# A change to a kernel

A Trainium2 kernel in raw Bass. Each change is traced through the code before it is run; then its result is given, and at the end why.

## The inputs

From the reference program:

~~~python
D_MODEL = 1024
BATCH = 1
SEQ = 512
DEPTH = 2
N_A_LAYERS = DEPTH // 2
N_B_LAYERS = DEPTH - N_A_LAYERS
NORM_EPS = 1e-6
RWKV_HEAD = 64
RWKV_HEADS = D_MODEL // RWKV_HEAD
DECAY_LORA = max(32, int(round(1.8 * (D_MODEL ** 0.5) / 32)) * 32)
AAA_LORA = max(32, int(round(1.8 * (D_MODEL ** 0.5) / 32)) * 32)
GATE_LORA = max(32, int(round(0.6 * (D_MODEL ** 0.8) / 32)) * 32)
GN_EPS = RWKV_HEAD * 1e-5
N_SHIFT_MIX = 6
DIL_PATTERNS = ((128, 1), (512, 4), (2048, 16))
N_DIL_GROUPS = len(DIL_PATTERNS)
DIL_HEADS = 8
DIL_HEAD_DIM = 64
Q_WIDTH = N_DIL_GROUPS * DIL_HEADS * DIL_HEAD_DIM
ATTN_OUT_WIDTH = DIL_HEADS * DIL_HEAD_DIM
N_EXPERT_GROUPS = 4
EXPERTS_PER_GROUP = 4
N_EXPERTS = N_EXPERT_GROUPS * EXPERTS_PER_GROUP
TOP_K_INNER = 2
EXPERT_HIDDEN = D_MODEL // 2
kernel_name = "yoco_rwkv7_dilated_hmoe"
~~~

The reference program's inputs, by name, type and shape:

~~~text
x: float32 [1, 512, 1024]
norm_mix_g: float32 [2, 1024]
norm_ffn_g: float32 [2, 1024]
rwkv_mu: float32 [1, 6, 1024]
rwkv_w_r: float32 [1, 1024, 1024]
rwkv_w_k: float32 [1, 1024, 1024]
rwkv_w_v: float32 [1, 1024, 1024]
rwkv_w0: float32 [1, 1024]
rwkv_w1: float32 [1, 1024, 64]
rwkv_w2: float32 [1, 64, 1024]
rwkv_a0: float32 [1, 1024]
rwkv_a1: float32 [1, 1024, 64]
rwkv_a2: float32 [1, 64, 1024]
rwkv_g1: float32 [1, 1024, 160]
rwkv_g2: float32 [1, 160, 1024]
rwkv_k_k: float32 [1, 1024]
rwkv_k_a: float32 [1, 1024]
rwkv_r_k: float32 [1, 16, 64]
rwkv_ln_w: float32 [1, 1024]
rwkv_ln_b: float32 [1, 1024]
rwkv_w_o: float32 [1, 1024, 1024]
kv_norm_g: float32 [1024]
w_kv: float32 [1024, 3072]
attn_w_q: float32 [1, 1024, 1536]
attn_w_o: float32 [1, 512, 1024]
moe_w_grp: float32 [2, 1024, 4]
moe_b_grp: float32 [2, 4]
moe_w_exp: float32 [2, 1024, 16]
moe_b_exp: float32 [2, 16]
moe_w_gate: float32 [2, 16, 1024, 512]
moe_w_up: float32 [2, 16, 1024, 512]
moe_w_down: float32 [2, 16, 512, 1024]
final_norm_g: float32 [1024]
~~~

## The kernel

This version passes the check below. Parts that the changes do not touch are left out, as marked.

~~~python
import concourse.bass as bass
from concourse import mybir
from contextlib import ExitStack
fp32 = mybir.dt.float32
i32 = mybir.dt.int32
fp32r = mybir.dt.float32r
ALU = mybir.AluOpType
ACT = mybir.ActivationFunctionType
AX = mybir.AxisListType
P = 128
T = 512
D = 1024
J = T // P
KT = D // P
HD = 64
H = D // HD
LORA = 64
GLORA = 160
# ... lines 19 to 24 stand in the diff
MU, W0, A0, KK_, KA_, RK_, GMIX, GFFN, GKV = 0, 48, 56, 64, 72, 80, 88, 104, 120
class Chain:
    def __init__(self, eng, sem):
        self.eng, self.sem, self.base, self.n = eng, sem, 0, 0
    def inc(self, ins):
        ins.then_inc(self.sem, 1)
        self.n += 1
        return ins
    def wait(self):
        self.eng.wait_ge(self.sem, self.base + self.n)
# ... lines 35 to 38 left out
        self.before, self.per = self.base + self.n, per
# ... lines 40 to 43 left out
def square_tile(nc, act, g, j, junk, done):
    if j:
        act.wait_ge(done, j)
    nc.scalar.activation(junk, g["h"][:, j, :], ACT.Square, accum_out=g["ss"][:, j:j + 1]).then_inc(done, 1)
def router_load(sp, g, io, layer):
    router_gain(sp, g, io, layer)
    router_weights(sp, g, io, layer)
def router_gain(sp, g, io, layer):
    sp.dma_start(g["gain"][:, :], io["norm_ffn_g"][layer:layer + 1, :].to_broadcast([P, D])).then_inc(g["moe_in"], 16)
def router_weights(sp, g, io, layer):
    rows = lambda x: io[x][layer].rearrange("(k p) n -> p k n", p=P)
    sp.dma_start(g["wr"][:, :, 0:4], rows("moe_w_grp")).then_inc(g["moe_in"], 16)
# ... lines 56 to 61 stand in the diff
        self.nc, self.stage, self.sems = nc, stage + "_", []
        self.callback(self.clear)
    def clear(self):
        if self.sems:
            self.nc.clear_and_free_semaphores(self.sems)
# ... lines 67 to 72 stand in the diff
        self.sems.append(self.nc.alloc_semaphore(self.stage + name))
        return self.sems[-1]
def constants(nc, pool, g, sem):
    ch = Chain(pool, sem)
# ... lines 77 to 80 left out
        ch.link(nc.gpsimd.affine_select(out=m, in_=m, compare_op=op, fill=fill, base=base,
                                        pattern=[[step, m.shape[1]]], channel_multiplier=per_partition))
# ... lines 83 to 86 left out
    ch.link(nc.gpsimd.tensor_copy(g["quarters"][:, :], g["ident"][:, 0:20]))
    for c in range(32, P, 32):
        ch.link(nc.gpsimd.tensor_tensor(g["quarters"][:, :], g["quarters"][:, :], g["ident"][:, c:c + 20], ALU.add))
    for rows, base in ((P, C), (C, 0)):
# ... lines 91 to 94 left out
    for i in range(2):
        ch.link(nc.gpsimd.tensor_copy(g["ident2"][HD * i:HD * i + HD, :], g["ident"][HD * i:HD * i + HD, HD * i:HD * i + HD]))
# ... lines 97 to 103 stand in the diff
    ch.link(nc.gpsimd.tensor_copy(g["iota"], g["ints"][:, 0:P]))
    return ch.n
def rwkv_project(nc, io, g, rw):
    with Scope(nc, "project") as s:
        xT, n, e1 = rw["xT"], rw["n"], rw["e1"]
# ... lines 109 to 111 left out
        xhi, xlo = (s.sb(x, [P, KT, T], fp32r) for x in ["xhi", "xlo"])
        hf = g["h"][:, :, :].rearrange("p a b -> p (a b)")
        raw = [hf[:, 2048 * i:2048 * i + 2048].rearrange("p (k n) -> p k n", k=4) for i in range(2)]
# ... lines 115 to 117 left out
        ss = s.sb("ss", [P, J])
        rstd = s.sb("rstd", [P, J])
# ... lines 120 to 131 left out
        xhat = kf.rearrange("p (j d) -> p j d", j=J)
# ... lines 133 to 139 left out
        hid = rf[:, 2048:2048 + T]
        gout = flat(n).rearrange("p (j d) -> p j d", j=J)
        vout = rf.rearrange("p (j d) -> p j d", j=J)
        bank = g["bank"]
        x_in = [s.sem(f"x_in{j}") for j in range(J)]
        par_in, lora_g, lora_wa = map(s.sem, ["par_in", "lora_g", "lora_wa"])
        piece_in = [s.sem(f"piece_in{i}") for i in range(2)]
        part_ok, temp_ok, xh_ok, xl_ok, hi_ok, lo_ok, piece_used = map(s.sem, ["part_ok", "temp_ok", "xh_ok", "xl_ok", "hi_ok", "lo_ok", "piece_used"])
        sumsq, rms, rstd_ok, xhat_ok, root_in = map(s.sem, ["sumsq", "rms", "rstd_ok", "xhat_ok", "root_in"])
        par_tr, par_ok, rest_ok, tr, ev_t, zero_ok = map(s.sem, ["par_tr", "par_ok", "rest_ok", "tr", "ev_t", "zero_ok"])
# ... lines 150 to 153 left out
        ROW = {"g": 5, "w": 1, "a": 4, "k": 2, "v": 3, "r": 0}
# ... lines 155 to 272 left out
            nc.tensor.transpose(bank[7][:, 0:P], parrow[:, :], g["ident"][:, :]).then_inc(par_tr, 1)
# ... lines 274 to 277 left out
                    ins = nc.tensor.transpose(bank[kt][:, P * j:P * j + P], xhat[:, j, P * kt:P * kt + P], g["ident"][:, :])
# ... lines 279 to 584 left out
def rwkv_chunks(nc, io, g, rw):
    GP = 4
    with Scope(nc, "chunks") as s:
        r, k, w, a, n, e1, e2, tmp = (rw[x] for x in ["r", "k", "w", "a", "n", "e1", "e2", "tmp"])
# ... lines 589 to 600 left out
        sv, zb, low = (s.sb(x, [P, KT, HD]) for x in ["sv", "zb", "low"])
        bank = g["bank"]
        PER = {"setup": 1, "ar_ok": 3, "bk_ok": 4, "q0_ok": 4,
               "sc_done": 4, "n_done": 1, "sq_done": 5, "pow_done": 6,
               "zv_done": 1, "zs_done": 1, "u_done": 1, "carry_done": 2, "rec_done": 2,
               "mk_ok": 8, "la_ok": 8, "n_ok": 2, "q_ok": 15, "s_ok": 4,
               "sq_ok": 10, "nt_a": 4, "nt_d": 4, "z_ok": 2, "u_ok": 4, "y_ok": 2,
# ... lines 608 to 614 stand in the diff
        two = lambda rd: slice(2 * rd, 2 * rd + 2)
        cols = lambda m, width, at=0: slice(at + width * (m % GP), at + width * (m % GP) + width)
# ... lines 617 to 624 left out
        def wait(eng, name, c, k):
            if c * PER[name] + k > 0:
                eng.wait_ge(sem[name], c * PER[name] + k)
        def inc(ins, name):
            return ins.then_inc(sem[name], 16 if "_in" in name else 1)
        first = lambda x, i: rw[x][:, :, P * i:P * i + P]
        Z = [first("w", 0), first("w", 1), first("a", 0), first("a", 1)]
        VT, GT = [first("r", 0), first("r", 1)], [first("k", 0), first("k", 1)]
        lnw, lnb, sq, first_flat = first("n", 0), first("n", 1), first("e2", 0), first("e2", 1)
# ... lines 634 to 637 left out
        product_bank = lambda j, x: bank[2 * (j % 2) + x]
        mu, var = s.sb("mu", [P, J, H]), s.sb("var", [P, J, H])
# ... lines 640 to 651 stand in the diff
# ... lines 652 to 681 left out
            for c in range(NC + 2):
                if c < NC:
                    if c >= 2:
                        wait(sp, "rec_done", c - 2, 2)
# ... lines 686 to 696 stand in the diff
# ... lines 697 to 699 left out
                if c == 7:
                    for kt in range(4, KT):
# ... lines 702 to 711 stand in the diff
            every = slice(0, KT)
            inc(nc.gpsimd.memset(sv[:, :, :], 0.0), "setup")
            def keys(c):
                at = slice(c * C, c * C + C)
                if c >= 3:
                    wait(pool, "rec_done", c - 3, 2)
# ... lines 718 to 755 left out
            for c in range(NC):
# ... lines 757 to 760 left out
                if c == 0:
                    expert_constants(nc, pool, g, late_ok)
# ... lines 763 to 768 stand in the diff
                inc(nc.scalar.activation(dst, src, ACT.Copy), name)
            def four(b, at=0):
# ... lines 771 to 816 left out
            for c in range(NC + 1):
# ... lines 818 to 840 left out
                if c < NC:
# ... lines 842 to 850 left out
                    else:
# ... lines 852 to 866 stand in the diff
            def first_keys():
                at = slice(0, C)
# ... lines 869 to 926 left out
# ... lines 927 to 937 stand in the diff
# ... lines 938 to 977 left out
# ... lines 978 to 992 stand in the diff
            def scores(c, rd):
# ... lines 994 to 1114 left out
                    ins = nc.tensor.transpose(turned_bank(j, kt // 4)[:, P * (kt % 4):P * (kt % 4) + P], Z[j][:, kt, :], g["ident"][:, :])
                    if kt % 4 == 3:
                        inc(ins, "turn_done")
            def product(j, steps=range(2 * KT)):
                if 0 in steps:
                    wait(pe, "zt_a", j, 1)
                    wait(pe, "zt_d", j, 1)
                    if j >= 2:
                        wait(pe, "h_ok", j - 2, 2)
                    elif j == 0:
                        wait(pe, "wo_in", 1, 0)
                        wait(pe, "q_ok", NC - 1, 15)
                        wait(pe, "nt_a", NC - 1, 4)
                        wait(pe, "nt_d", NC - 1, 4)
                    else:
                        wait(pe, "sq_ok", NC - 1, 10)
                for i in steps:
                    x, kt = i // KT, i % KT
                    ins = mm(product_bank(j, x)[:, :], zT(kt, j), wo(kt)[:, 2 * x:2 * x + 2, :], start=kt == 0, stop=kt == KT - 1)
                    if kt == KT - 1:
                        inc(ins, "o_done")
# ... lines 1136 to 1187 left out
            product(0, range(8, 16))
            turn(2)
# ... lines 1190 to 1197 stand in the diff
    FH = D // 2
# ... lines 1199 to 1208 stand in the diff
        xhi = [s.sb(f"xhi{i}", [P, KT, P], fp32r) for i in range(2)]
        xlo = [s.sb(f"xlo{i}", [P, KT, P], fp32r) for i in range(2)]
        sg = s.sb("sg", [P, FH])
        hid = s.sb("hid", [P, FH])
# ... lines 1213 to 1222 stand in the diff
        rank = s.sb("rank", [P, J, NE])
# ... lines 1224 to 1233 left out
        slot = s.sb("slot", [P, NE * J])
# ... lines 1235 to 1237 left out
        outcol = s.sb("outcol", [P, 1], i32)
# ... lines 1239 to 1246 stand in the diff
        comb_ok, turn, pe_turn, xg_zero, out_ok = map(s.sem, ["comb_ok", "turn", "pe_turn", "xg_zero", "out_ok"])
        root_in, out_done, stored = map(s.sem, ["root_in", "out_done", "stored"])
        pick_ok, pick_done, pick_T, last_mm, last_ok, late_ok = map(s.sem, ["pick_ok", "pick_done", "pick_T", "last_mm", "last_ok", "late_ok"])
# ... lines 1250 to 1253 left out
        side = lambda b: slice(64 * b, 64 * b + 64)
        def loop_sems(tag):
# ... lines 1256 to 1262 stand in the diff
        block = s.enter_context(nc.Block())
        xnT2 = xnT[:, :, :].rearrange("p a b -> p (a b)").rearrange("p (j d) -> p j d", j=J)
        hot_in = lambda w: w[:, 0:2 * J * P].rearrange("p (k j r) -> p k j r", k=2, j=J)
        hot, late = hot_in(wlo[3]), [None] + [hot_in(wlo[b]) for b in range(J - 1)]
        par_in = g["moe_in"]
        PAR = 80 * (layer + 1)
# ... lines 1269 to 1279 left out
        def load_piece(sp, m, n, slot, kind, e, half):
            sp.wait_ge(m["split_ok"], n + 1)
            w = io["moe_w_" + kind][layer, bass.ds(e, 1), :, :]
            w = w[:, :, 512 * half:512 * half + 512] if kind == "down" else w[:, 512 * half:512 * half + 512, :]
# ... lines 1284 to 1290 stand in the diff
            dve.wait_ge(m["hi_ok"], n + 2)
            nc.vector.tensor_tensor(wlo[slot % SPLITS][:, :], raw[slot % 6][:, :], whi[slot % SPLITS][:, :].bitcast(fp32), ALU.subtract).then_inc(m["split_ok"], 1)
        def product(pe, m, n, slot, b, hi, lo, k0, begin, end):
            pe.wait_ge(m["split_ok"], n + 7)
            wh, wl = (w[slot % SPLITS][:, :].rearrange("p (k n) -> p k n", k=4) for w in (whi, wlo))
            for k in range(4):
                nc.tensor.matmul(bank[b][:, :], hi[:, k0 + k, :], wh[:, k, :], start=begin and k == 0, stop=False)
                nc.tensor.matmul(bank[b][:, :], hi[:, k0 + k, :], wl[:, k, :], start=False, stop=False)
                ins = nc.tensor.matmul(bank[b][:, :], lo[:, k0 + k, :], wh[:, k, :], start=False, stop=end and k == 3)
            ins.then_inc(m["piece_used"], 1)
# ... lines 1301 to 1306 left out
                    ins = nc.tensor.transpose(bank[b][:, 64 * kt:64 * kt + 64], xg[side(b), P * kt:P * kt + P], g["ident"][side(b), side(b)])
# ... lines 1308 to 1314 left out
                    ins = nc.tensor.transpose(bank[4 + 3 * b][:, 64 * kt:64 * kt + 64], hid[side(b), P * kt:P * kt + P], g["ident"][side(b), side(b)])
# ... lines 1316 to 1387 left out
            return eng.If(longest > P)
# ... lines 1389 to 1396 stand in the diff
            rounds(sp, load_round)
            for half in range(2):
# ... lines 1399 to 1405 stand in the diff
                sp.wait_ge(main["split_ok"], 6 + 6 * NE)
# ... lines 1407 to 1416 left out
        def _(pool):
# ... lines 1418 to 1421 left out
            nc.gpsimd.tensor_copy(slot[:, :], outidx[:, :]).then_inc(slot_ok, 1)
            pool.wait_ge(ms_ok, 1)
            for k in range(2):
                chosen = v64[1 + k][:, :, :, :].rearrange("p j g e -> p j (g e)")
                nc.gpsimd.tensor_tensor(mtok[:, k, :, 0:NE], chosen, g["tokrow"][:, :].rearrange("p (j x) -> p j x", x=1).to_broadcast([P, J, NE]),
                                        ALU.mult).then_inc(mtok_ok, 1)
# ... lines 1428 to 1434 stand in the diff
                pool.wait_ge(m["col_ok"], c + 2)
# ... lines 1436 to 1472 left out
                outputs(NE * T)
# ... lines 1474 to 1485 stand in the diff
            nc.scalar.activation(v4[5][:, :], v4[5][:, :], ACT.Exp).then_inc(e2_ok, 1)
# ... lines 1487 to 1529 left out
            for j in range(J):
                act.wait_ge(last_ok, 2 * j + 2)
                square_tile(nc, act, g, j, raw[0][:, 0:D], squared)
                if result is not None:
                    act.wait_ge(squared, j + 1)
                    act.wait_ge(root_in, 1)
                    nc.scalar.activation(ss[:, j:j + 1], g["ss"][:, j:j + 1], ACT.Sqrt, scale=1.0 / D, bias=g["eps"][:, 0:1]).then_inc(rms, 1)
# ... lines 1537 to 1551 stand in the diff
            el = lg[:, :, NG:].rearrange("p j (g e) -> p j g e", g=NG)
# ... lines 1553 to 1562 stand in the diff
# ... lines 1563 to 1688 left out
# ... lines 1689 to 1695 stand in the diff
# ... lines 1696 to 1709 left out
                for j in range(J):
                    combine(j, near, 2, late_ok)
# ... lines 1712 to 1744 stand in the diff
# ... lines 1745 to 1770 left out
                        ins = nc.tensor.transpose(bank[0][:, P * j:P * j + P], picks[:, j, :], g["ident"][:, :])
# ... lines 1772 to 1799 left out
def attention(nc, io, g):
    h, bank = g["h"], g["bank"]
    G, AH = 3, 8
    W = AH * HD
    SCALE = HD ** -0.5
    FAR = -1.0e30
    with Scope(nc, "attn") as s:
# ... lines 1807 to 1820 stand in the diff
        near, stat = s.sb("near", [P, J, 2, AH]), s.sb("stat", [P, J, 2, AH])
# ... lines 1822 to 1824 left out
# ... lines 1825 to 1830 stand in the diff
            s.sem, ["pool_order", "mask_ok", "res_mm", "m2_ok", "s_done", "sm_ok", "max_ok", "p_ok", "t_done", "pt_ok", "o_done", "o_ev"])
        order, own_ok, stat_ok, d_ok, e_ok, faded, l_ok, inv_ok, scaled, far_done, weighed, merged, otr, out_done, h_ok = map(
            s.sem, ["order", "own_ok", "stat_ok", "d_ok", "e_ok", "faded", "l_ok", "inv_ok", "scaled", "far_done", "weighed", "merged", "otr", "out_done", "h_ok"])
        piece_in = [s.sem(f"piece_in{i}") for i in range(2)]
        hi_ok, lo_ok, piece_used, oh_ok, ol_ok = map(s.sem, ["hi_ok", "lo_ok", "piece_used", "oh_ok", "ol_ok"])
        first_in, hi0_ok, lo0_ok, root_in = map(s.sem, ["first_in", "hi0_ok", "lo0_ok", "root_in"])
        units = [(0, hh, jp) for jp in range(J // 2) for hh in range(AH)] + [(gi, hh, None) for gi in (1, 2) for hh in range(AH)]
        NU = len(units)
# ... lines 1839 to 1841 left out
        pieces = [(gi, kind, kh) for gi in range(G) for kind in range(3) for kh in range(2)]
# ... lines 1843 to 1877 left out
        def split_lo(dve, n):
            dve.wait_ge(hi_ok, n)
            for k in range(4):
# ... lines 1881 to 1889 stand in the diff
# ... lines 1890 to 1921 left out
        def _(sp):
            for n in range(NP + 2):
# ... lines 1924 to 1933 left out
# ... lines 1934 to 1940 stand in the diff
# ... lines 1941 to 1994 left out
        def _(act):
# ... lines 1996 to 2023 left out
            for sl in range(NPROJ // 4):
                for kh in range(2):
                    for i in range(4):
# ... lines 2027 to 2029 left out
                        if kh == 1 and u % 2 == 0:
# ... lines 2031 to 2033 left out
                            ins.then_inc(ev_a, 1)
# ... lines 2035 to 2038 left out
            for b in range(4):
# ... lines 2040 to 2048 stand in the diff
            dve.wait_ge(rms, 1)
            V.reciprocal(rstd[:, :], ss[:, :]).then_inc(rstd_ok, 1)
            dve.wait_ge(rstd_ok, 1)
            for j in range(J):
                V.tensor_scalar(xhat[:, j, :], h[:, j, :], rstd[:, j:j + 1], None, ALU.mult).then_inc(xhat_ok, 1)
# ... lines 2054 to 2150 left out
            for u in range(2 * J):
# ... lines 2152 to 2157 stand in the diff
                pe.wait_ge(xhat_ok, j + 1)
                for kt in range(KT):
                    ins = nc.tensor.transpose(bank[kt][:, P * j:P * j + P], xhat[:, j, P * kt:P * kt + P], g["ident"][:, :])
                    if j == J - 1:
                        ins.then_inc(tr, 1)
# ... lines 2163 to 2182 left out
                    ins = nc.tensor.transpose(bank[6][:, P * i:P * i + P], pr[u % 2][:, P * i:P * i + P], g["ident"][:, :])
# ... lines 2184 to 2218 left out
                    ins = nc.tensor.transpose(bank[b][:, P * j:P * j + P], oacc[:, j, P * b:P * b + P], g["ident"][:, :])
                ins.then_inc(otr, 1)
            def product(u, kts):
                half, j = u // J, u % J
                for kt in kts:
                    pe.wait_ge(ol_ok, kt + 1)
                    ins = three_passes(out_bank(u)[:, :], [v[:, kt, P * j:P * j + P] for v in (oh, ol)], [v[half][:, kt, :] for v in (whi, wlo)], kt == 0, kt == W // P - 1)
                if W // P - 1 in kts:
                    ins.then_inc(out_done, 1)
# ... lines 2228 to 2287 left out
            product(3, range(0, 3))
# ... lines 2289 to 2296 stand in the diff
    with top:
        g = {
            "ident": top.sb("ident", [P, P]), "par": top.sb("par", [P, P]), "eps": top.sb("eps", [P, 3]),
            "blockones": top.sb("blockones", [P, P]), "chmask": top.sb("chmask", [P, P]), "upper": top.sb("upper", [P, P]), "late": top.sb("late", [P, 4 * P]), "h": top.sb("h", [P, J, D]),
            "ident2": top.sb("ident2", [P, C]), "down4": top.sb("down4", [P, 4]), "base16": top.sb("base16", [P, 16]), "tokrow": top.sb("tokrow", [P, J]), "ints": top.sb("ints", [P, P], i32), "lowmask": top.sb("lowmask", [P, C]), "bonus": top.sb("bonus", [P, J, H]), "ss": top.sb("ss", [P, J]),
            "gain": top.sb("gain", [P, D]), "br": top.sb("br", [P, 20]), "quarters": top.sb("quarters", [P, 20]),
            "moe_in": top.sem("moe_in"),
# ... lines 2304 to 2309 stand in the diff
        io["g_dram"] = nc.dram_tensor("g_dram", [T, D], fp32).ap()
        for i in range(2):
            io[f"xn_dram{i}"] = nc.dram_tensor(f"xn_dram{i}", [T, D], fp32).ap()
        io["out_dram"] = nc.dram_tensor("out_dram", [16 * T, D], fp32).ap()
        io["y_dram"] = nc.dram_tensor("y_dram", [T, D], fp32).ap()
        io["v_dram"] = nc.dram_tensor("v_dram", [T, D], fp32).ap()
        with nc.Block() as block:
            @block.gpsimd
            def _(pool):
# ... lines 2319 to 2321 left out
                ch.link(nc.gpsimd.memset(g["ident"][:, :], 0.0))
# ... lines 2323 to 2330 stand in the diff
            rwkv_chunks(nc, io, g, rw)
# ... lines 2332 to 2351 left out
def kernel(**inputs):
# ... lines 2353 to 2357 left out
    arrays, io = {}, {}
    for name in _INS:
        a = _np.ascontiguousarray(inputs[name])
        arrays[f"in_{name}_dram"] = a
        io[name] = nc.dram_tensor(f"in_{name}_dram", a.shape, _mybir.dt.from_np(a.dtype), kind="ExternalInput").ap()
# ... lines 2363 to 2366 left out
~~~

## The check

Each version is built for the chip and then run in the instruction-level simulator with its race detector on. The run must end, and the outputs must be finite and agree with the reference within bounds. A version can fail by a data race, a semaphore race, a deadlock, NaN or inf, wrong values, a read of memory that it has not written, or a refusal by the build. The simulator fills memory that was never written with NaN and refuses most reads of bytes that still belong to an earlier tile.

## Change 1, to the kernel above

~~~diff
--- before.py
+++ after.py
@@ -19,6 +19,7 @@
 C = 64
 NC = T // C
 SLAB = 4096
+KEPT = 141824
 NORM_EPS = 1e-6
 GN_EPS = HD * 1e-5
 DECAY = float(-(2.718281828459045 ** -0.5))
@@ -56,6 +57,81 @@
     sp.dma_start(g["wr"][:, :, 4:20], rows("moe_w_exp")).then_inc(g["moe_in"], 16)
     sp.dma_start(g["br"][:, 0:4], io["moe_b_grp"][layer:layer + 1, :].to_broadcast([P, 4])).then_inc(g["moe_in"], 16)
     sp.dma_start(g["br"][:, 4:20], io["moe_b_exp"][layer:layer + 1, :].to_broadcast([P, 16])).then_inc(g["moe_in"], 16)
+def front_parts(s, rows):
+    f = {x: s.sem("front_" + x) for x in ["sq0", "sq1", "bias", "root", "rstd", "xn", "tr", "ev_a", "ev_d", "lg", "row_a", "row_d", "lg_done"]}
+    nrm = s.sb("front_norm", [P, 5 * J])
+    f["rows"] = rows
+    f.update((x, nrm[:, J * i:J * i + J]) for i, x in enumerate(["part0", "part1", "shift", "rms", "scale"]))
+    return f
+FRONT_BANKS = ((4, 5), (6, 7), (4, 5), (0, 1))
+def front_square(nc, g, f, j, x, junk):
+    nc.scalar.activation(junk, g["h"][:, j, 512 * x:512 * x + 512], ACT.Square, accum_out=f[f"part{x}"][:, j:j + 1]).then_inc(f[f"sq{x}"], 1)
+def front_shift(nc, dve, f, j):
+    dve.wait_ge(f["sq0"], j + 1)
+    nc.vector.tensor_scalar(f["shift"][:, j:j + 1], f["part0"][:, j:j + 1], 1.0 / D, NORM_EPS, ALU.mult, ALU.add).then_inc(f["bias"], 1)
+def front_root(nc, act, f, j):
+    act.wait_ge(f["sq1"], j + 1)
+    act.wait_ge(f["bias"], j + 1)
+    nc.scalar.activation(f["rms"][:, j:j + 1], f["part1"][:, j:j + 1], ACT.Sqrt, scale=1.0 / D, bias=f["shift"][:, j:j + 1]).then_inc(f["root"], 1)
+def front_tile(nc, dve, g, f, layer, j):
+    dve.wait_ge(f["root"], j + 1)
+    nc.vector.reciprocal(f["scale"][:, j:j + 1], f["rms"][:, j:j + 1]).then_inc(f["rstd"], 1)
+    if j == 0:
+        dve.wait_ge(g["moe_in"], 80 * (layer + 1))
+    dve.wait_ge(f["rstd"], j + 1)
+    for x in range(2):
+        at = slice(512 * x, 512 * x + 512)
+        nc.vector.scalar_tensor_tensor(out=g["xn"][:, j, at], in0=g["h"][:, j, at], scalar=f["scale"][:, j:j + 1], in1=g["gain"][:, at],
+                                       op0=ALU.mult, op1=ALU.mult).then_inc(f["xn"], 1)
+def front_store(sp, g, f, io, layer, j):
+    sp.wait_ge(f["xn"], 2 * j + 2)
+    sp.dma_start(io[f"xn_dram{layer}"][P * j:P * j + P, :], g["xn"][:, j, :]).then_inc(g["xn_st"], 16)
+def front_turn(nc, pe, g, f, j):
+    if j == 2:
+        pe.wait_ge(f["ev_a"], 1)
+        pe.wait_ge(f["ev_d"], 1)
+    for kt in range(KT):
+        if kt % 4 == 0:
+            pe.wait_ge(f["xn"], 2 * j + kt // 4 + 1)
+        ins = nc.tensor.transpose(g["bank"][FRONT_BANKS[j][kt // 4]][:, P * (kt % 4):P * (kt % 4) + P], g["xn"][:, j, P * kt:P * kt + P], g["ident"][:, :])
+        if kt % 4 == 3:
+            ins.then_inc(f["tr"], 1)
+def front_pieces(g, j, x):
+    return g["xnT"][:, 4 * x:4 * x + 4, P * j:P * j + P], g["bank"][FRONT_BANKS[j][x]][:, :].rearrange("p (k t) -> p k t", k=4)
+def front_copy_a(nc, act, g, f, j):
+    act.wait_ge(f["tr"], 2 * j + 1)
+    dst, src = front_pieces(g, j, 0)
+    nc.scalar.activation(dst, src, ACT.Copy).then_inc(f["ev_a"], 1)
+def front_copy_d(nc, dve, g, f, j):
+    dve.wait_ge(f["tr"], 2 * j + 2)
+    dst, src = front_pieces(g, j, 1)
+    nc.vector.tensor_copy(dst, src).then_inc(f["ev_d"], 1)
+def front_logits(nc, pe, g, f, layer, j):
+    if j == 0:
+        pe.wait_ge(g["moe_in"], 80 * (layer + 1))
+    for kt in range(KT):
+        if kt % 4 == 0:
+            pe.wait_ge(f["ev_d" if kt else "ev_a"], j + 1)
+        c = 32 * (kt % 4)
+        ins = nc.tensor.matmul(g["bank"][2][c:c + 32, P * j:P * j + P], g["wr"][:, kt, :], g["xnT"][:, kt, P * j:P * j + P], start=kt < 4, stop=kt >= 4)
+    ins.then_inc(f["lg"], 1)
+def front_rows_a(nc, act, g, f):
+    act.wait_ge(f["lg"], 3)
+    nc.scalar.activation(f["rows"][:, 0:3 * P], g["bank"][2][:, 0:3 * P], ACT.Copy).then_inc(f["row_a"], 1)
+def front_rows_d(nc, dve, g, f):
+    dve.wait_ge(f["lg"], 4)
+    nc.vector.tensor_copy(f["rows"][:, 3 * P:4 * P], g["bank"][2][:, 3 * P:4 * P]).then_inc(f["row_d"], 1)
+def front_sum(nc, pe, g, f):
+    for j in range(J):
+        if j == 0:
+            pe.wait_ge(f["row_a"], 1)
+        elif j == 3:
+            pe.wait_ge(f["row_d"], 1)
+        nc.tensor.matmul(g["bank"][3][:, 20 * j:20 * j + 20], f["rows"][:, P * j:P * j + P], g["quarters"][:, :], start=True, stop=True)
+def first_weights(sp, g, io, layer, pieces):
+    for n in pieces:
+        w = io["moe_w_gate" if n < 2 else "moe_w_up"][layer, 0, 512 * (n % 2):512 * (n % 2) + 512, :]
+        sp.dma_start(g["raw"][n][:, :].rearrange("p (k n) -> p k n", k=4), w.rearrange("(k p) n -> p k n", p=P)).then_inc(g["raw_in"][n], 16)
 class Scope(ExitStack):
     def __init__(self, nc, stage):
         super().__init__()
@@ -67,6 +143,11 @@
             self.nc.all_engine_barrier()
     def sb(self, name, shape, dt=fp32):
         return self.enter_context(self.nc.sbuf_tensor(self.stage + name, shape, dt))
+    def space_to(self, at):
+        here = -(-self.nc.sbuf_base // 32) * 32
+        if at > here:
+            self.sb("space", [P, (at - here) // 4])
+        assert self.nc.sbuf_base == at
     def ps(self, name, shape, dt=fp32):
         return self.enter_context(self.nc.psum_tensor(self.stage + name, shape, dt))
     def sem(self, name):
@@ -97,7 +178,6 @@
         ch.link(nc.gpsimd.memset(g["blockones"][HD * i:HD * i + HD, HD * i:HD * i + HD], 1.0))
 def expert_constants(nc, pool, g, sem):
     ch = Chain(pool, sem)
-    ch.inc(nc.gpsimd.memset(g["gain"][:, :], 0.0))
     ch.inc(nc.gpsimd.memset(g["wr"][:, :, :], 0.0))
     ch.inc(nc.gpsimd.memset(g["ones"], 1.0))
     ch.link(nc.gpsimd.iota(g["ints"][:, 0:P], pattern=[[1, P]], base=0, channel_multiplier=0))
@@ -608,7 +688,7 @@
                "v_in0": 32, "v_in1": 32,
                "lnw_in": 16, "lnb_in": 16, "vt_in0": 16, "vt_in1": 16, "gt_in0": 16, "gt_in1": 16, "wo_in": 128, "x_in": 16,
                "gate_ok": 4, "mu_ok": 1, "cent_ok": 1, "square_ok": 1, "var_ok": 1, "root_ok": 1, "rstd_ok": 1, "norm_ok": 2, "out_ok": 1,
-               "turn_done": 2, "zt_a": 1, "zt_d": 1, "o_done": 2, "h_ok": 2, "squared": 1}
+               "turn_done": 2, "zt_a": 1, "zt_d": 1, "o_done": 2, "h_ok": 2}
         sem = {x: s.sem(x) for x in PER}
         half = lambda b: slice(C * b, C * b + C)
         pairs = lambda gr: slice(GP * gr, GP * gr + GP)
@@ -640,12 +720,14 @@
         by_head = lambda t: t.rearrange("p q (x v) -> p q x v", v=HD)
         small = lambda t, j: t[:, j, :].rearrange("p (q x) -> p q x", q=KT)
         wide = lambda t, j: t[:, j, :].rearrange("p (q x v) -> p q x v", q=KT, v=1).to_broadcast([P, KT, 2, HD])
-        late_ok, blank_st = s.sem("late_ok"), s.sem("blank_st")
+        late_ok, blank_ok, blank_st = s.sem("late_ok"), s.sem("blank_ok"), s.sem("blank_st")
+        blank = g["raw"][5][:, 0:D]
+        f = front_parts(s, low[:, :, :].rearrange("p a b -> p (a b)"))
         block = s.enter_context(nc.Block())
         @block.sync
         def _(sp):
             def blank_rows(e):
-                sp.dma_start(io["out_dram"][P * e:P * e + P, :], g["gain"][:, :]).then_inc(blank_st, 16)
+                sp.dma_start(io["out_dram"][P * e:P * e + P, :], blank).then_inc(blank_st, 16)
             def tokens(c, gr):
                 return io["v_dram"][C * c:C * c + C, 512 * gr:512 * gr + 512].rearrange("t (m x v) -> t m x v", x=2, v=HD)
             def tile_rows(d, j):
@@ -686,11 +768,8 @@
                     for gr in range(2):
                         inc(sp.dma_start(VU[c % 2][half(gr), pairs(gr), :, :], tokens(c, gr)), f"v_in{c % 2}")
                 if c == 2:
-                    sp.wait_ge(late_ok, 5)
-                    router_weights(sp, g, io, 0)
-                if 2 <= c < 10:
-                    blank_rows(2 * c - 4)
-                    blank_rows(2 * c - 3)
+                    sp.wait_ge(late_ok, 4)
+                    router_load(sp, g, io, 0)
                 operands_of_tiles(c)
                 if c == 6:
                     wait(sp, "ar_ok", NC - 1, 3)
@@ -702,10 +781,14 @@
                         projection_rows(kt, c, kt - 2 if kt < 7 else 5)
             wait(sp, "rec_done", NC - 2, 2)
             inc(sp.dma_start(g["h"][:, :, :], io["x"][0].rearrange("(j p) d -> p j d", p=P)), "x_in")
-            wait(sp, "x_in", 1, 0)
+            sp.wait_ge(blank_ok, 1)
+            for e in range(16):
+                blank_rows(e)
+            wait(sp, "s_ok", NC - 1, 4)
+            first_weights(sp, g, io, 0, range(4))
+            for j in range(J):
+                front_store(sp, g, f, io, 0, j)
             sp.wait_ge(blank_st, 16 * 16)
-            router_gain(sp, g, io, 0)
-            sp.wait_ge(g["moe_in"], 80)
         @block.gpsimd
         def _(pool):
             last = lambda c, mm: e1[:, mm, c * C + C - 1:c * C + C].to_broadcast([P, KT, HD])
@@ -763,6 +846,8 @@
                 for j, step in todo.get(c, []):
                     gates(j, step)
                     wait(pool, "gate_ok", j, step + 1)
+            wait(pool, "rec_done", NC - 1, 2)
+            nc.gpsimd.memset(blank, 0.0).then_inc(blank_ok, 1)
         @block.scalar
         def _(act):
             def strip(dst, src, name):
@@ -852,15 +937,28 @@
                         turned_z(1)
                     if c in (3, 5, 7):
                         square_of((c - 3) // 2)
+            def squares(j):
+                for x in range(2):
+                    wait(act, "h_ok", j, x + 1)
+                    if j:
+                        act.wait_ge(f[f"sq{x}"], j)
+                    front_square(nc, g, f, j, x, first_flat[:, 4 * x:4 * x + 4, :])
             turned_z(2)
             square_of(3)
             root(3)
+            for j in range(2):
+                squares(j)
+                front_root(nc, act, f, j)
             turned_z(3)
-            for j in range(J):
-                wait(act, "h_ok", j, 2)
-                if j:
-                    wait(act, "squared", j, 0)
-                inc(nc.scalar.activation(first_flat, g["h"][:, j, :].rearrange("p (q c) -> p q c", q=KT), ACT.Square, accum_out=g["ss"][:, j:j + 1]), "squared")
+            front_copy_a(nc, act, g, f, 0)
+            front_copy_a(nc, act, g, f, 1)
+            squares(2)
+            front_root(nc, act, f, 2)
+            front_copy_a(nc, act, g, f, 2)
+            squares(3)
+            front_root(nc, act, f, 3)
+            front_rows_a(nc, act, g, f)
+            front_copy_a(nc, act, g, f, 3)
         @block.vector
         def _(dve):
             mask = g["chmask"]
@@ -927,11 +1025,14 @@
             def turned_z(j):
                 wait(dve, "turn_done", j, 2)
                 inc(nc.vector.tensor_copy(zT4(1, j), turned_bank(j, 1)[:, :].rearrange("p (k t) -> p k t", k=4)), "zt_d")
-            def residual(j):
-                for x in range(2):
-                    wait(dve, "o_done", j, x + 1)
-                    hh = g["h"][:, j, 512 * x:512 * x + 512]
-                    inc(nc.vector.tensor_tensor(hh, product_bank(j, x)[:, :], hh, ALU.add), "h_ok")
+            def residual(j, x):
+                wait(dve, "o_done", j, x + 1)
+                hh = g["h"][:, j, 512 * x:512 * x + 512]
+                inc(nc.vector.tensor_tensor(hh, product_bank(j, x)[:, :], hh, ALU.add), "h_ok")
+            def tile_front(j):
+                front_shift(nc, dve, f, j)
+                wait(dve, "h_ok", j, 2)
+                front_tile(nc, dve, g, f, 0, j)
             first_keys()
             for rd in range(4):
                 masked(0, rd)
@@ -978,15 +1079,30 @@
             mean(3)
             center(3)
             wait(dve, "x_in", 0, 16)
-            residual(0)
+            residual(0, 0)
+            residual(0, 1)
             variance(3)
             scale(3)
             gain(3)
             extra(3)
-            residual(1)
+            tile_front(0)
+            residual(1, 0)
+            residual(1, 1)
+            tile_front(1)
             turned_z(3)
-            residual(2)
-            residual(3)
+            front_copy_d(nc, dve, g, f, 0)
+            residual(2, 0)
+            residual(2, 1)
+            front_copy_d(nc, dve, g, f, 1)
+            tile_front(2)
+            residual(3, 0)
+            front_copy_d(nc, dve, g, f, 2)
+            front_shift(nc, dve, f, 3)
+            residual(3, 1)
+            wait(dve, "h_ok", 3, 2)
+            front_tile(nc, dve, g, f, 0, 3)
+            front_copy_d(nc, dve, g, f, 3)
+            front_rows_d(nc, dve, g, f)
         @block.tensor
         def _(pe):
             mm = nc.tensor.matmul
@@ -1190,8 +1306,21 @@
             product(1)
             product(2, range(0, 8))
             turn(3)
+            front_turn(nc, pe, g, f, 0)
             product(2, range(8, 16))
-            product(3)
+            wait(pe, "zt_a", 3, 1)
+            wait(pe, "zt_d", 3, 1)
+            front_turn(nc, pe, g, f, 1)
+            product(3, range(0, 8))
+            front_turn(nc, pe, g, f, 2)
+            product(3, range(8, 16))
+            wait(pe, "h_ok", 3, 1)
+            for j in range(3):
+                front_logits(nc, pe, g, f, 0, j)
+            front_turn(nc, pe, g, f, 3)
+            front_logits(nc, pe, g, f, 0, 3)
+            wait(pe, "h_ok", 3, 2)
+            front_sum(nc, pe, g, f)
 def moe(nc, io, g, layer, result=None):
     h, bank = g["h"], g["bank"]
     NE, NG, EG = 16, 4, 4
@@ -1199,10 +1328,8 @@
     SPLITS = 4
     PIECE = 2048
     with Scope(nc, f"moe{layer}") as s:
-        xn = s.sb("xn", [P, J, D])
-        xnT = s.sb("xnT", [P, KT, T])
-        gb, wr, br = g["gain"], g["wr"], g["br"]
-        raw = [s.sb(f"raw{i}", [P, PIECE]) for i in range(6)]
+        xn, xnT, raw = g["xn"], g["xnT"], g["raw"]
+        gb, br = g["gain"], g["br"]
         whi = [s.sb(f"whi{i}", [P, PIECE], fp32r) for i in range(SPLITS)]
         wlo = [s.sb(f"wlo{i}", [P, PIECE], fp32r) for i in range(SPLITS)]
         xg = s.sb("xg", [P, D])
@@ -1213,10 +1340,10 @@
         hhi = s.sb("hhi", [P, FH // P, P], fp32r)
         hlo = s.sb("hlo", [P, FH // P, P], fp32r)
         yo = s.sb("yo", [P, D])
+        s.space_to(KEPT)
+        s.sb("kept", [P, 10 * PIECE])
         ss, rstd = s.sb("ss", [P, J]), s.sb("rstd", [P, J])
         lg = s.sb("logits", [P, J, NG + NE])
-        lgT = hid
-        lgT_done, lgT_ok = s.sem("lgT_done"), s.sem("lgT_ok")
         v4 = [s.sb(f"v4_{i}", [P, J]) for i in range(10)]
         v16 = [s.sb(f"v16_{i}", [P, J, 4]) for i in range(7)]
         v64 = [s.sb(f"v64_{i}", [P, J, NG, EG]) for i in range(5)]
@@ -1239,8 +1366,8 @@
         most = s.sb("most", [P, 2])
         most_in = v16[6][:, :, :].rearrange("p a b -> p (a b)")
         mosti = s.sb("mosti", [P, 1], i32)
-        squared, rms, rstd_ok, xhat_ok, xn_ok, xn_st, tr, ev_a, ev_d, lg_done, order = map(
-            s.sem, ["squared", "rms", "rstd_ok", "xhat_ok", "xn_ok", "xn_st", "tr", "ev_a", "ev_d", "lg_done", "order"])
+        squared, rms, rstd_ok, order = map(s.sem, ["squared", "rms", "rstd_ok", "order"])
+        xn_st, XN = g["xn_st"], 64 * (layer + 1)
         gs_ok, eg_ok, d_ok, e2_ok, ms_ok, rank_done, pos_ok, mtok_ok, hot_ok, idx_mm, idx_ok, late_hot, late_mm = map(
             s.sem, ["gs_ok", "eg_ok", "d_ok", "e2_ok", "ms_ok", "rank_done", "pos_ok", "mtok_ok", "hot_ok", "idx_mm", "idx_ok", "late_hot", "late_mm"])
         comb_in = [s.sem(f"comb_in{i}") for i in range(J)]
@@ -1256,7 +1383,8 @@
             r = {x: s.sem(tag + x) for x in ["hi_ok", "split_ok", "piece_used", "xt_done", "xh_ok", "xl_ok", "sg_ok", "hid_ok", "ht_done", "hh_ok", "hl_ok",
                                              "y_ok", "col_ok", "oc_ok", "xg_in", "y_st", "y_free"]}
             r["lead"] = 2 if tag else SPLITS
-            r["raw_in"] = [s.sem(f"{tag}raw_in{i}") for i in range(6)]
+            r["raw_in"] = [s.sem(f"{tag}raw_in{i}") for i in range(6)] if tag else g["raw_in"]
+            r["before"] = 0 if tag else NE * layer
             return r
         main, more = loop_sems(""), loop_sems("more_")
         xn_dram, out_dram = io[f"xn_dram{layer}"], io["out_dram"]
@@ -1284,7 +1412,7 @@
             sp.dma_start(raw[slot % 6][:, :].rearrange("p (k n) -> p k n", k=4),
                          w.rearrange("a (k p) n -> p (a k) n", p=P)).then_inc(m["raw_in"][slot % 6], 16)
         def split_hi(act, m, n, slot, uses):
-            act.wait_ge(m["raw_in"][slot % 6], uses * 16)
+            act.wait_ge(m["raw_in"][slot % 6], (uses + m["before"]) * 16)
             act.wait_ge(m["piece_used"], n + 1)
             nc.scalar.activation(whi[slot % SPLITS][:, :], raw[slot % 6][:, :], ACT.Copy).then_inc(m["hi_ok"], 1)
         def split_lo(dve, m, n, slot):
@@ -1389,8 +1517,9 @@
         @block.sync
         def _(sp):
             def load_round(e, x):
-                first = isinstance(e, int) and e == 0
-                todo = [("gate", 0, e), ("gate", 1, e)] + ([] if first else [("down", 0, e - 1), ("down", 1, e - 1)]) + [("up", 0, e), ("up", 1, e)]
+                if isinstance(e, int) and e == 0:
+                    return
+                todo = [("gate", 0, e), ("gate", 1, e), ("down", 0, e - 1), ("down", 1, e - 1), ("up", 0, e), ("up", 1, e)]
                 for k, (kind, half, ee) in enumerate(todo):
                     n, slot, uses = piece(e, x, k)
                     load_piece(sp, main, n, slot, kind, ee, half)
@@ -1399,7 +1528,6 @@
                 n, slot, uses = piece(NE, 0, half)
                 load_piece(sp, main, n, slot, "down", NE - 1, half)
             if result is not None:
-                sp.wait_ge(xn_ok, J)
                 sp.dma_start(gb[:, :], io["final_norm_g"].rearrange("(a d) -> a d", a=1).to_broadcast([P, D])).then_inc(par_in, 16)
             sp.wait_ge(pos_ok, 2)
             with overflow(sp):
@@ -1428,7 +1556,7 @@
                 nc.gpsimd.tensor_tensor(mtok[:, k, :, NE:2 * NE], chosen, g["tokpart"][:, :].rearrange("p (j x) -> p j x", x=1).to_broadcast([P, J, NE]),
                                         ALU.mult).then_inc(mtok_ok, 1)
             pool.wait_ge(idx_ok, 1)
-            pool.wait_ge(xn_st, 16)
+            pool.wait_ge(xn_st, XN)
             def fetch(m, col, c):
                 pool.wait_ge(m["xt_done"], c + 1)
                 nc.gpsimd.tensor_copy(idxcol[:, :], idx[:, bass.ds(col, 1)]).then_inc(m["col_ok"], 1)
@@ -1474,12 +1602,6 @@
         @block.scalar
         def _(act):
             start(act, main, ["hi_ok", "xh_ok", "sg_ok", "hh_ok", "y_ok", "y_free"])
-            nc.scalar.activation(ss[:, :], g["ss"][:, :], ACT.Sqrt, scale=1.0 / D, bias=g["eps"][:, 0:1]).then_inc(rms, 1)
-            act.wait_ge(xn_ok, J)
-            act.dma_start(xn_dram.rearrange("(j p) d -> p j d", p=P), xn[:, :, :]).then_inc(xn_st, 16)
-            for kt in range(0, KT, 2):
-                act.wait_ge(tr, kt + 1)
-                nc.scalar.activation(xnT[:, kt, :], bank[kt][:, :], ACT.Copy).then_inc(ev_a, 1)
             act.wait_ge(gs_ok, 1)
             nc.scalar.activation(v16[0][:, :, :], v16[0][:, :, :], ACT.Exp).then_inc(eg_ok, 1)
             act.wait_ge(d_ok, 1)
@@ -1537,15 +1659,6 @@
         @block.vector
         def _(dve):
             start(dve, main, ["split_ok", "xl_ok", "hid_ok", "hl_ok"])
-            dve.wait_ge(rms, 1)
-            nc.vector.reciprocal(rstd[:, :], ss[:, :]).then_inc(rstd_ok, 1)
-            dve.wait_ge(rstd_ok, 1)
-            dve.wait_ge(par_in, PAR)
-            for j in range(J):
-                nc.vector.scalar_tensor_tensor(out=xn[:, j, :], in0=h[:, j, :], scalar=rstd[:, j:j + 1], in1=gb[:, :], op0=ALU.mult, op1=ALU.mult).then_inc(xn_ok, 1)
-            for kt in range(1, KT, 2):
-                dve.wait_ge(tr, kt + 1)
-                nc.vector.tensor_copy(xnT[:, kt, :], bank[kt][:, :]).then_inc(ev_d, 1)
             ch = Chain(dve, order)
             V = nc.vector
             gl = lg[:, :, 0:NG]
@@ -1553,10 +1666,7 @@
             over = lambda t: t[:, :].rearrange("p (j x) -> p j x", x=1).to_broadcast([P, J, 4])
             reduce = lambda out, in_, op: ch.link(V.tensor_reduce(out=out, in_=in_, axis=AX.X, op=op))
             tt = lambda out, a, b, op: ch.link(V.tensor_tensor(out, a, b, op))
-            dve.wait_ge(lgT_done, 1)
-            V.tensor_copy(lgT[:, :], bank[0][:, :]).then_inc(lgT_ok, 1)
-            dve.wait_ge(lg_done, 1)
-            tt(lg[:, :, :], bank[1][:, 0:J * (NG + NE)].rearrange("p (j n) -> p j n", j=J),
+            tt(lg[:, :, :], bank[3][:, 0:J * (NG + NE)].rearrange("p (j n) -> p j n", j=J),
                br[:, :].rearrange("p (x n) -> p x n", x=1).to_broadcast([P, J, NG + NE]), ALU.add)
             gm, psum, m1, m2, top, dd = v4[0], v4[1], v4[2], v4[3], v4[4], v4[5]
             reduce(gm[:, :], gl, ALU.max)
@@ -1689,7 +1799,7 @@
             add_last(J - 1)
             with overflow(dve):
                 start(dve, more, ["split_ok", "xl_ok", "hid_ok", "hl_ok"])
-                dve.wait_ge(xn_st, 16)
+                dve.wait_ge(xn_st, XN)
                 for b in range(1, J):
                     ch.link(V.tensor_scalar(later[:, :, :], posf[:, :, :], float(P * b), None, ALU.subtract))
                     for k in range(2):
@@ -1712,33 +1822,16 @@
             if result is not None:
                 dve.wait_ge(par_in, PAR + 16)
                 for j in range(J):
-                    dve.wait_ge(rms, j + 2)
+                    dve.wait_ge(rms, j + 1)
                     V.reciprocal(rstd[:, j:j + 1], ss[:, j:j + 1]).then_inc(rstd_ok, 1)
-                    dve.wait_ge(rstd_ok, j + 2)
+                    dve.wait_ge(rstd_ok, j + 1)
                     V.scalar_tensor_tensor(out=h[:, j, :], in0=h[:, j, :], scalar=rstd[:, j:j + 1], in1=gb[:, :], op0=ALU.mult, op1=ALU.mult).then_inc(out_done, 1)
         @block.tensor
         def _(pe):
             start(pe, main, ["piece_used", "xt_done", "ht_done"])
             def keep_busy(times):
                 for _ in range(times):
-                    nc.tensor.matmul(bank[3][:, 0:P], g["ident"][:, :], g["ident"][:, :], start=True, stop=True)
-            keep_busy(4)
-            for j in range(J):
-                pe.wait_ge(xn_ok, j + 1)
-                for kt in range(KT):
-                    ins = nc.tensor.transpose(bank[kt][:, P * j:P * j + P], xn[:, j, P * kt:P * kt + P], g["ident"][:, :])
-                    if j == J - 1:
-                        ins.then_inc(tr, 1)
-            pe.wait_ge(par_in, PAR)
-            for kt in range(KT):
-                pe.wait_ge(ev_d if kt % 2 else ev_a, kt // 2 + 1)
-                c = 32 * (kt % 4)
-                last = nc.tensor.matmul(bank[0][c:c + 32, :], wr[:, kt, :], xnT[:, kt, :], start=kt < 4, stop=kt >= 4)
-            last.then_inc(lgT_done, 1)
-            pe.wait_ge(lgT_ok, 1)
-            for j in range(J):
-                ins = nc.tensor.matmul(bank[1][:, (NG + NE) * j:(NG + NE) * (j + 1)], lgT[:, P * j:P * j + P], g["quarters"][:, :], start=True, stop=True)
-            ins.then_inc(lg_done, 1)
+                    nc.tensor.matmul(bank[2][:, 0:P], g["ident"][:, :], g["ident"][:, :], start=True, stop=True)
             keep_busy(12)
             pe.wait_ge(ms_ok, 1)
             nc.tensor.matmul(bank[7][:, P:P + NE], g["upper"][:, :], msum[:, :], start=True, stop=True)
@@ -1807,14 +1900,10 @@
         xhat = s.sb("xhat", [P, J, D])
         whi = [s.sb(f"whi{i}", [P, 4, W], fp32r) for i in range(2)]
         wlo = [s.sb(f"wlo{i}", [P, 4, W], fp32r) for i in range(2)]
-        kT = [s.sb(f"kT{i}", [P, AH // 2, T]) for i in range(G)]
-        qT = [s.sb(f"qT{i}", [P, AH // 2, T]) for i in range(G)]
-        vv = [s.sb(f"v{i}", [P, J, W]) for i in range(G)]
-        smb, prb, pTb = (s.sb(x, [P, 2, T]) for x in ["scores", "probs", "pT"])
-        sm, pr, pT = ([v[:, i, :] for i in range(2)] for v in (smb, prb, pTb))
+        with nc.sbuf_tensor("attn_oh", [P, W // P, T], fp32r) as oh, nc.sbuf_tensor("attn_ol", [P, W // P, T], fp32r) as ol:
+            pass
+        xhi, xlo = (s.sb(x, [P, KT, T], fp32r) for x in ["xhi", "xlo"])
         oacc = s.sb("oacc", [P, J, W])
-        kept = [t[:, i, :] for t in (kT[0], qT[0]) for i in range(AH // 2)]
-        raw = [xhat[:, 2 * i:2 * i + 2, :].rearrange("p a b -> p (a b)").rearrange("p (k n) -> p k n", k=4) for i in range(2)]
         mask = [s.sb("mask0", [P, T]), g["blockones"], s.sb("mask2", [P, P])]
         residue = g["chmask"]
         ss, rstd = s.sb("ss", [P, J]), s.sb("rstd", [P, J])
@@ -1825,6 +1914,15 @@
         part = [None, s.sb("part1", [P, J, AH]), s.sb("part2", [P, J, AH])]
         fade = [None, s.sb("fade1", [P, J, AH]), s.sb("fade2", [P, J, AH])]
         inv = s.sb("inv", [P, J, AH])
+        s.space_to(KEPT)
+        kT, qT = [None] * G, [None] * G
+        for i in (1, 2, 0):
+            kT[i], qT[i] = s.sb(f"kT{i}", [P, AH // 2, T]), s.sb(f"qT{i}", [P, AH // 2, T])
+        vv = [s.sb(f"v{i}", [P, J, W]) for i in range(G)]
+        smb, prb, pTb = (s.sb(x, [P, 2, T]) for x in ["scores", "probs", "pT"])
+        sm, pr, pT = ([v[:, i, :] for i in range(2)] for v in (smb, prb, pTb))
+        kept = [t[:, i, :] for t in (kT[0], qT[0]) for i in range(AH // 2)]
+        raw = [xhat[:, 2 * i:2 * i + 2, :].rearrange("p a b -> p (a b)").rearrange("p (k n) -> p k n", k=4) for i in range(2)]
         squared, rms, rstd_ok, xhat_ok, tr, xh_ok, xl_ok, unit, ev_a, ev_d = map(
             s.sem, ["squared", "rms", "rstd_ok", "xhat_ok", "tr", "xh_ok", "xl_ok", "unit", "ev_a", "ev_d"])
         pool_order, mask_ok, res_mm, m2_ok, s_done, sm_ok, max_ok, p_ok, t_done, pt_ok, o_done, o_ev = map(
@@ -1881,9 +1979,7 @@
                 ins = nc.vector.scalar_tensor_tensor(out=wlo[n % 2][:, k, :], in0=raw_of(n)[:, k, :], scalar=gain(n, k) if n < NP else 1.0,
                                                      in1=whi[n % 2][:, k, :].bitcast(fp32), op0=ALU.mult, op1=ALU.subtract)
             ins.then_inc(lo_ok, 1)
-        with nc.sbuf_tensor("attn_xhi", [P, KT, T], fp32r) as xhi, nc.sbuf_tensor("attn_xlo", [P, KT, T], fp32r) as xlo:
-            pass
-        oh, ol = (s.sb(x, [P, W // P, T], fp32r) for x in ["oh", "ol"])
+        f = front_parts(s, pTb[:, 0, :])
         block = s.enter_context(nc.Block())
         def bank_of(u):
             return bank[u % 8 if u < 4 * BESIDE else u % 4]
@@ -1934,7 +2030,10 @@
                 sp.dma_start(raw_of(n), source(n).rearrange("(k p) n -> p k n", p=P)).then_inc(piece_in[n % 2], 16)
                 if n == 5:
                     router_load(sp, g, io, 1)
-            sp.wait_ge(g["moe_in"], 160)
+            sp.wait_ge(s_done, NU)
+            first_weights(sp, g, io, 1, range(4))
+            for j in range(J):
+                front_store(sp, g, f, io, 1, j)
         @block.gpsimd
         def _(pool):
             ch = Chain(pool, pool_order)
@@ -2040,9 +2139,21 @@
                 act.wait_ge(otr, b + 1)
                 nc.scalar.activation(in_order(oh[:, b, :]), by_residue(bank[b][:, :]), ACT.Copy).then_inc(oh_ok, 1)
             nc.scalar.activation(ss[:, 0:1], g["eps"][:, 0:1], ACT.Sqrt).then_inc(root_in, 1)
+            junk = lambda j, x: xhat[:, j, 512 * x:512 * x + 512]
+            for j in range(J):
+                act.wait_ge(h_ok, j + 1)
+                front_square(nc, g, f, j, 0, junk(j, 0))
             for j in range(J):
                 act.wait_ge(h_ok, J + j + 1)
-                square_tile(nc, act, g, j, xhat[:, 0, :], squared)
+                front_square(nc, g, f, j, 1, junk(j, 1))
+                if j == 0:
+                    act.wait_ge(root_in, 1)
+                front_root(nc, act, f, j)
+                if j == 2:
+                    front_copy_a(nc, act, g, f, 0)
+            for j in range(1, J):
+                front_copy_a(nc, act, g, f, j)
+            front_rows_a(nc, act, g, f)
         @block.vector
         def _(dve):
             V = nc.vector
@@ -2152,6 +2263,17 @@
                 dve.wait_ge(out_done, u + 1)
                 hh = h[:, u % J, 512 * (u // J):512 * (u // J) + 512]
                 V.tensor_tensor(hh, out_bank(u)[:, :], hh, ALU.add).then_inc(h_ok, 1)
+                if u == J - 1:
+                    for j in range(J):
+                        front_shift(nc, dve, f, j)
+                elif u >= J:
+                    dve.wait_ge(h_ok, u + 1)
+                    front_tile(nc, dve, g, f, 1, u - J)
+                if u == 2 * J - 2:
+                    front_copy_d(nc, dve, g, f, 0)
+            for j in range(1, J):
+                front_copy_d(nc, dve, g, f, j)
+            front_rows_d(nc, dve, g, f)
         @block.tensor
         def _(pe):
             for j in range(J):
@@ -2289,8 +2411,21 @@
             for u in range(4):
                 product(u, range(3, 4))
             pe.wait_ge(lo_ok, NP + 1)
-            for u in range(J, 2 * J):
+            for u in range(J, 2 * J - 1):
                 product(u, range(4))
+            pe.wait_ge(h_ok, J)
+            front_turn(nc, pe, g, f, 0)
+            product(2 * J - 1, range(4))
+            front_turn(nc, pe, g, f, 1)
+            pe.wait_ge(h_ok, 2 * J - 1)
+            front_logits(nc, pe, g, f, 1, 0)
+            front_turn(nc, pe, g, f, 2)
+            front_logits(nc, pe, g, f, 1, 1)
+            front_logits(nc, pe, g, f, 1, 2)
+            front_turn(nc, pe, g, f, 3)
+            front_logits(nc, pe, g, f, 1, 3)
+            pe.wait_ge(h_ok, 2 * J)
+            front_sum(nc, pe, g, f)
 _EXTRA = 0
 def build(nc, io, out):
     top = Scope(nc, "all")
@@ -2304,6 +2439,13 @@
             "bank": [top.ps(f"bank{i}", [P, 512]) for i in range(8)],
             "ready": top.sem("constants_ready"),
         }
+        names = [f"raw{i}" for i in range(6)]
+        shapes = dict([(x, [P, 2048]) for x in names] + [("xn", [P, J, D]), ("xnT", [P, KT, T])])
+        with Scope(nc, "kept") as kept:
+            kept.space_to(KEPT)
+            g.update((x, kept.sb(x, shapes[x])) for x in names + ["xn", "xnT"])
+        g["raw"] = [g[x] for x in names]
+        g["raw_in"], g["xn_st"] = [top.sem(x + "_in") for x in names], top.sem("xn_st")
         g["tokpart"] = g["eps"][:, 2:3]
         g["wr"] = g["late"][:, 0:2 * P].rearrange("p (k n) -> p k n", k=KT)
         g["iota"], g["ones"] = g["late"][:, 2 * P:3 * P], g["late"][:, 3 * P:4 * P]
@@ -2323,8 +2465,10 @@
                 nc.gpsimd.affine_select(out=g["ident"][:, :], in_=g["ident"][:, :], compare_op=ALU.not_equal, fill=1.0, base=0,
                                         pattern=[[-1, P]], channel_multiplier=1)
         with Scope(nc, "rwkv") as s:
-            rw = {n: s.sb("rw_" + n, [P, KT, T]) for n in ["r", "k", "w", "a", "n", "e1"]}
+            rw = {n: s.sb("rw_" + n, [P, KT, T]) for n in ["r", "k", "w", "a", "n"]}
             rw["xT"] = s.sb("rw_xT", [P, KT, T + 1])
+            s.space_to(KEPT)
+            rw["e1"] = s.sb("rw_e1", [P, KT, T])
             rw["e2"] = rw["xT"][:, :, 0:T]
             rwkv_project(nc, io, g, rw)
             rw["tmp"] = s.sb("rw_tmp", [P, KT, T])
~~~

### Trace

1. Hunks in order.
- `KEPT = 141824`, a fixed SBUF offset.
- New `front_*` helpers: norm, `g["xn"]`, transposes into `FRONT_BANKS`, `g["xnT"]`, logits in bank 2, sums in bank 3; `first_weights` fills `g["raw"][0..3]`.
- `space_to` pads to an address.
- `expert_constants` loses the `gain` memset (`late_ok` 5 to 4).
- Chunks: `squared` removed; `blank` is `raw5[:, 0:D]`; `rows` is `low`; new tails on all five engines.
- moe: `xn`, `xnT`, `raw` come from `g`; `space_to` and a `kept` placeholder; front removed; `xn_st` waits become `XN`; `raw_in` offset `before`; logits read from bank 3; `rms`, `rstd_ok` waits `j + 1`.
- Attention: allocations reordered, `oh`/`ol` alias `xhi`, fronts added.
- Build: `kept` scope; `rw_e1` placed at `KEPT`.

2. Addresses. Each raw is 8192 bytes: raw0 at 141824, raw1 150016, raw2 158208, raw3 166400, raw4 174592, raw5 182784, `xn` 190976, `xnT` 207360, end 223744. `10 * PIECE` × 4 = 81920 = 49152 + 16384 + 16384. The Trainium skill ("SBUF — State Buffer") gives 224 KiB active per partition, 229376 bytes, leaving 5632.

3. moe space after `kept`: `ss`, `rstd` 32 each; `lg` 320; `v4` 320; `v16` 448; `v64` 1280; `rank` 256; `slot` 256; four small ones 128; about 3100. Further tensors are left out, so the total cannot be formed. The tensors before `KEPT` take 90112 printed bytes (`whi`, `wlo` 65536; `xg`, `yo` 8192; `xhi`, `xlo`, `sg`, `hid`, `hhi`, `hlo` 24576 corrected gives 98304), below the mark; the top scope takes about 27 KB by printed shapes.

4. Attention space. Before `KEPT`: `xhat` 16384, `whi`/`wlo` 32768, `xhi`/`xlo` 32768, `oacc` 8192, small ones: about 95 KB. After: six `kT`/`qT` 49152, `vv` 24576, three buffers 12288, ending at 141824 + 86016 = 227840; `front_norm` 80 more, 227920, under 229376. Whether more is allocated in the omitted lines is not printed.

5. Attention aliasing. raw0..3 lie on `kT[1]`, `qT[1]`, `kT[2]`, `qT[2]`. These are read by the score matmuls, and the load waits `sp.wait_ge(s_done, NU)`, which closes that reuse. `xn` lies on `vv[0]`, `vv[1]`; `xnT` on `vv[2]`, `smb`, `prb`. `front_tile` follows `h_ok`, which follows `out_done`, `ol_ok`, `otr`, downstream of all attention units. `pTb` starts at 223744, outside the kept range, so `rows` does not touch `xnT`.

6. Chunks aliasing. `e1` covers raw0 and raw1; `rw_tmp` follows at 158208 over raw2 and raw3. `first_weights` waits `s_ok` at the last chunk's full count, 4. The last readers of `e1` and `tmp` are left out. Earlier chunk tensors, then `sv`, `zb`, `low`, start at 174592 and run over raw4, raw5, `xn`, `xnT` and past them; the memset of `blank` waits `rec_done` (NC−1, 2). Which tensors lie under `blank` and `xn` is not printed.

7. `late_ok`: two `ch.inc` memsets, an iota link, a copy link give 4, matching `sp.wait_ge(late_ok, 4)`. `router_load` is five DMAs, 80; the second call gives 160; `front_tile` waits `80 * (layer + 1)`. In layer 1 the final gain DMA into `gb` lost its `xn_ok` wait, but the readers of `gain` now sit in the previous scope, behind its barrier, and its 16 makes `PAR + 16` = 176.

8. `raw_in`. Layer 0: one preload of slots 0 to 3, fifteen rounds, and the tail pieces. Total pieces 4 + 90 + 2 = 96 = 6 × 16, so each slot counts 16 uses if `piece` continues round-robin; `before = NE * layer` = 16 agrees. Nothing waits on the preload inside the issuing scope, but `split_hi` waits the count before reading. `xn_st`: four stores, 64 per layer, `XN` 64 and 128.

9. `x_in`. The removed `wait(sp, "x_in", 1, 0)` guarded the gain load only; the vector engine keeps `wait(dve, "x_in", 0, 16)`.

10. Chunks banks. `product_bank(j, x)` is 0,1 for even j, 2,3 for odd. `front_turn(3)` writes banks 0,1; their last reader `residual(2, x)` precedes `h_ok` (3,1), which the PE waits. `front_logits` writes bank 2 after `h_ok` (3,1) = 7, the completion of `residual(3, 0)`. `front_sum` writes bank 3 after (3,2) = 8. `front_turn(2)` reuses 4,5 after `ev_a`, `ev_d` ≥ 1. `turned_bank` is left out; `front_turn(1)` on 6,7 waits `zt_a`, `zt_d` of tile 3.

11. Bank 2 against its readers. The PE order ends: logits 0,1,2; `front_turn(3)`; `front_logits(3)`. `front_rows_a` waits `lg ≥ 3` and reads `bank[2][:, 0:3 * P]` on ScalarE, all partitions. `front_logits(3)` writes `bank[2][c:c + 32, 384:512]`. Are the two ordered? The Trainium skill ("PSUM — Partial Sum Buffer") says two engines on one bank and quadrant collide even at disjoint columns. `front_logits(3)` waits `ev_a ≥ 4` at kt = 0 and `ev_d ≥ 4` at kt = 4, never `row_a`.

12. In chunks the ScalarE order is `front_rows_a`, then `front_copy_a(3)`, whose completion gives `ev_a` = 4. The same page calls the ScalarE queue strict FIFO, so the row copy precedes that increment, though no semaphore wait for the row copy lies between the two. The chain `lg ≥ 3`, rows copy, `ev_a` = 4, logits 3 orders them.

13. In attention the order is reversed: `for j in range(1, J): front_copy_a(...)`, then `front_rows_a`. `ev_a` = 4 comes from copy 3, before the rows copy. The PE then starts `front_logits(nc, pe, g, f, 1, 3)` on bank 2 at once, while ScalarE, with `lg ≥ 3` long met, starts reading bank 2 columns 0 to 383. The first wait on `row_a` is in `front_sum`, after those matmuls. No line orders the read against the writes, and both start off the same event, so they overlap on quadrants 0 to 3 of bank 2. This is a bank conflict.

14. Accumulation in bank 2. Per tile, kt 0 to 3 start in quadrants 0 to 3, kt 4 to 7 add in the same quadrants; each group finishes before the next tile's start, and clearing bits leaves data. `front_rows_d` waits `lg ≥ 4`; `front_sum` waits `row_a`, `row_d`. In attention that VectorE read of bank 2 is also unordered with the ScalarE read of step 13.

15. Deadlock, chunks: VectorE `front_copy_d(2)` needs `tr ≥ 6`, from `front_turn(2)`, needing `xn ≥ 6` and `ev_d ≥ 1`, both earlier. `residual(3, 1)` needs `product(3, 8..16)`, which follows. ScalarE `front_rows_a` needs `lg ≥ 3`, needing `ev_a`, `ev_d` ≥ 3, earlier on both. `front_root(3)` needs `sq1` 4 after `h_ok` 8, independent of logits. No cycle. Attention: `front_copy_d(0)` at u = 6 needs `front_turn(0)`, needing `h_ok ≥ 4` and tile 0; u = 7 needs product 7, next. `front_logits(0)` needs `h_ok ≥ 7` and copies 0. No cycle.

16. moe: the opening `rms` and `rstd_ok` increments are gone, so `j + 1` fits. Bank 3 was written in the previous scope, behind the barrier; `keep_busy` moved to bank 2, away from the VectorE read of bank 3.

17. Weighing. Space fits by printed lines, counts agree, no cycle is found. The fault that the printed lines show on every schedule is the unordered ScalarE read and TensorE write of bank 2 in attention's tail. The version is forecast to fail there with a PSUM bank conflict.

Verdict before the run: it fails with a data race (chance of passing: 30 in 100).

### Result

The version failed with a data race.

~~~text
PsumBankConflict: PSUM bank conflict (core 0): PE WRITE(all_bank2) and the earlier Activation READ(all_bank2) both use PSUM bank 2, partitions 0-31, and nothing orders them: the earlier instruction is Activation instruction #958 and engine PE is only synchronized with Activation instructions through #957.
Prior Instruction I-9133 : ACT Activation wait:S[attn_front_lg]>=3 out=[dt.float32@attn_pT_set:[[1024, 128], [1, 384]]] in=[dt.float32@all_bank2_set:[[512, 128], [1, 384]], 0, 1, 0] func=ActivationFunctionType.Copy  update:S[attn_front_row_a]++1
Current Instruction I-11477 :  PE Matmult wait:S[attn_front_ev_a]>=4 out=[dt.float32@all_bank2_set+384:[[512, 32], [1, 128]]] in=[dt.float32@kept_xnT_set+384:[[4096, 128], [1, 128]], dt.float32@all_late_set:[[512, 128], [1, 32]]] start_tensor_calc=True stop_tensor_calc=False tile_size=(128, 32) tile_position=(0, 0) 
~~~

## Trying a fix

Step 13 found this: Activation I-9133 (#958) is attention's `front_rows_a`, and PE I-11477, waiting `S[attn_front_ev_a]>=4`, is the first matmul of `front_logits(nc, pe, g, f, 1, 3)`. That count reaches only #957, `front_copy_a` of tile 3; the row copy must precede it.

~~~diff
--- before.py
+++ after.py
@@ -2152,7 +2152,8 @@
                 if j == 2:
                     front_copy_a(nc, act, g, f, 0)
-            for j in range(1, J):
+            for j in range(1, J - 1):
                 front_copy_a(nc, act, g, f, j)
             front_rows_a(nc, act, g, f)
+            front_copy_a(nc, act, g, f, J - 1)
         @block.vector
         def _(dve):
~~~

The row copy now stands before the copy that raises `ev_a` to 4, as in the chunks tail, so the PE's wait covers it, and `lg` = 4 then covers VectorE's read. No cycle arises: `lg` = 3 needs only copies 0 to 2 on both engines. All counts and the space stay as they were. What remains is a later fault in layer 1's moe, such as its `raw_in` counts, which the stop may have hidden. Chance of passing: 86 in 100.

The patched version passed the check.

The pass confirms that placing `front_rows_a` before tile 3's copy orders both conflicting accesses, and that no later fault shows in the simulator; it was not run on a chip. This cures the fault in the order chunks already uses. It gives up running tile 3's copy ahead of the row copy; that copy never could run before `lg` = 3, since the transposes it waits for follow `front_logits` of tile 2 in the PE's order. The forecast's "`lg` = 3 needs only copies 0 to 2 on both engines" leaves out two waits, `moe_in` at 160 and `h_ok` at 7; both are met before VectorE's copies 1 and 2, so its finding of no cycle stands.

## Why change 1 failed

The deciding rule is that of the Trainium skill, "PSUM — Partial Sum Buffer": two engines must be kept apart by bank and quadrant, not by address. Before the change all the logits in bank 0 were read by one copy, after `lgT_done` from the last matmul, so no later logits write could meet the read. By that page a chip would raise the collision error when the accesses overlap, and the read may return wrong data (not run).

The trace in hindsight. Step 13 decided it, with the rule from step 11 and the safe order in chunks from step 12. The second fault, in step 14 (the VectorE and ScalarE reads of bank 2), is closed by the same move: in the patched version `lg` = 4 follows `ev_a` = 4, which follows the row copy. Step 9 is false in "guarded the gain load only": `wait(sp, "x_in", 1, 0)` waited for the load of `h`, and reuse of the gain tile was guarded by `sp.wait_ge(blank_st, 16 * 16)`. In step 3 the figure 90112 is a slip: the parts it lists sum to 98304, as its own correction says, and the conclusion stands. Steps 3, 4, 6, 8 and 10 rested on left-out lines. The build accepted the space totals, and the patched version, unchanged there, passes with that aliasing and those `raw_in` counts, without deadlock, in the simulator.

To carry over. When two engines use one PSUM bank and quadrant, even at different columns and even if both only read, check that something orders the two accesses. Here one way is that the semaphore value the matmul waits for is raised after the row copy's read, as in the patched version. A helper shared by two stages needs this check at each call site, since the call order may differ.
